# A change to a kernel

A Trainium2 kernel in Tile. Each change is traced through the code before it is run; then its result is given, and at the end why.

## The inputs

From the reference program:

~~~python
D_MODEL = 1024
BATCH = 1
SEQ = 1024
DEPTH = 1
HEAD_DIM = 64
N_ATTN_HEADS = 16
D_ATTN = N_ATTN_HEADS * HEAD_DIM
N_RWKV_HEADS = D_MODEL // HEAD_DIM
D_RWKV = N_RWKV_HEADS * HEAD_DIM
ROPE_DIM = HEAD_DIM // 4
ROPE_THETA = 500000.0
DILATED_GROUPS = ((128, 1), (512, 4), (2048, 16))
BLOCK = 128
DECAY_LORA = 64
ICLR_LORA = 64
GATE_LORA = 128
D_FF = -(-8 * D_MODEL // (3 * 256)) * 256
RMS_EPS = 1e-6
GN_EPS = 64e-5
N_BRANCHES = 2
D_SHIFTED = 3 * D_RWKV + DECAY_LORA + ICLR_LORA + GATE_LORA
D_IN_PROJ = 3 * D_ATTN + D_SHIFTED + N_BRANCHES * D_MODEL
kernel_name = "hybrid_dilated_attn_rwkv7_block"
_drawn_inputs = setup_inputs
def setup_inputs(seed: int = 0) -> dict:
    key = jax.random.key(seed)
    ks = jax.random.split(key, 22)
    f32 = jnp.float32
    L = DEPTH
    def nrm(k, shape, scale):
        return jax.random.normal(k, shape, f32) * scale
    return {
        "x": nrm(ks[0], (BATCH, SEQ, D_MODEL), 1.0),
        "norm_mix_g": 1.0 + nrm(ks[1], (L, D_MODEL), 0.02),
        "w_in": nrm(ks[2], (L, D_MODEL, D_IN_PROJ), D_MODEL ** -0.5),
        "shift_mu": jax.random.uniform(ks[3], (L, D_SHIFTED), f32),
        "decay_w0": jax.random.uniform(ks[4], (L, D_RWKV), f32, -6.0, 1.0),
        "decay_w2": nrm(ks[5], (L, DECAY_LORA, D_RWKV), 0.1 * DECAY_LORA ** -0.5),
        "iclr_a0": nrm(ks[6], (L, D_RWKV), 0.1),
        "iclr_a2": nrm(ks[7], (L, ICLR_LORA, D_RWKV), 0.1 * ICLR_LORA ** -0.5),
        "gate_g2": nrm(ks[8], (L, GATE_LORA, D_RWKV), GATE_LORA ** -0.5),
        "k_k": 0.85 + nrm(ks[9], (L, D_RWKV), 0.02),
        "k_a": 1.0 + nrm(ks[10], (L, D_RWKV), 0.02),
        "r_k": nrm(ks[11], (L, N_RWKV_HEADS, HEAD_DIM), 0.1),
        "ln_x_w": 1.0 + nrm(ks[12], (L, D_RWKV), 0.02),
        "ln_x_b": nrm(ks[13], (L, D_RWKV), 0.02),
        "proj_attn": nrm(ks[14], (L, D_ATTN, D_MODEL), D_ATTN ** -0.5),
        "proj_rwkv": nrm(ks[15], (L, D_RWKV, D_MODEL), D_RWKV ** -0.5),
        "w_out": nrm(ks[16], (L, D_MODEL, D_MODEL), D_MODEL ** -0.5),
        "norm_ffn_g": 1.0 + nrm(ks[17], (L, D_MODEL), 0.02),
        "ffn_w_gate": nrm(ks[18], (L, D_MODEL, D_FF), D_MODEL ** -0.5),
        "ffn_w_up": nrm(ks[19], (L, D_MODEL, D_FF), D_MODEL ** -0.5),
        "ffn_w_down": nrm(ks[20], (L, D_FF, D_MODEL), D_FF ** -0.5),
        "norm_final_g": 1.0 + nrm(ks[21], (D_MODEL,), 0.02),
    }
def setup_inputs(seed=0):
    import zlib
    import numpy as np
    out = dict(_drawn_inputs(seed))
    spreads = {}
    factors = {'norm_mix_g': 4.18,
     'decay_w2': 64.0,
     'iclr_a0': 4.132,
     'iclr_a2': 4.331,
     'k_k': 200.0,
     'k_a': 8.0,
     'ln_x_w': 200.0,
     'ln_x_b': 200.0,
     'norm_ffn_g': 31.512,
     'norm_final_g': 20.729}
    for name, (base, spread) in spreads.items():
        noise = np.random.default_rng([zlib.crc32(name.encode()), seed]).standard_normal(out[name].shape)
        drawn = base * np.exp(spread * noise) if base else spread * noise
        out[name] = __import__('jax').numpy.asarray(drawn.astype(out[name].dtype))
    for name, factor in factors.items():
        out[name] = (out[name] * factor).astype(out[name].dtype)
    return out
~~~

## The kernel

This version passes the check below. Parts that the changes do not touch are left out, as marked.

~~~python
from contextlib import ExitStack
import numpy as np
import concourse.bass as bass
import concourse.tile as tile
from concourse import mybir
from concourse.masks import make_identity
F32 = mybir.dt.float32
F32R = mybir.dt.float32r
BF16 = mybir.dt.bfloat16
AF = mybir.ActivationFunctionType
ALU = mybir.AluOpType
PSUM = bass.MemoryType.PSUM
P = 128
S = 1024
DM = 1024
KT = DM // P
NH = 16
HD = 64
NPAIR = NH // 2
HALF = 512
NF = 2816 // P
L = 64
NCH = HALF // L
NEG = -1.0e30
UNITS = ((0, 0), (1, 0), (0, 1), (1, 1))
LAG = 2
SOFT = 24 + 4 * LAG + 16
EG = 1.0
S0 = 0.3
# ... lines 30 to 36 stand in the diff
    half = 8
    inv = np.float32(500000.0) ** (-np.arange(half, dtype=np.float32) * np.float32(2.0 / 16))
    ang = np.arange(S, dtype=np.float32)[:, None] * inv.astype(np.float32)[None, :]
    cos, sin = np.cos(ang).astype(np.float32).T, np.sin(ang).astype(np.float32).T
    rc = np.ones((P, S), np.float32)
    rs = np.zeros((P, S), np.float32)
    for h in range(2):
        o = h * HD
        rc[o : o + 8] = cos
        rc[o + 8 : o + 16] = cos
        rs[o : o + 8] = -sin
        rs[o + 8 : o + 16] = sin
    d = 7 * P + np.arange(P)[:, None] - np.arange(S)[None, :]
# ... lines 50 to 70 left out
VECS = [
    ("norm_mix_g", 0, 8), ("shift_mu", 8, 26), ("decay_w0", 34, 8), ("iclr_a0", 42, 8),
    ("k_k", 50, 8), ("k_a", 58, 8), ("r_k", 66, 8), ("ln_x_w", 74, 8), ("ln_x_b", 82, 8),
# ... lines 74 to 77 left out
def chain_of(gens):
    for g in gens:
        yield from g
def mixed(*jobs):
    live = [[g, (e - s) / n, s + 0.5 * (e - s) / n] for g, n, s, e in jobs]
    while live:
# ... lines 84 to 90 left out
        yield j[0]
def run(*jobs, first_only=False):
    n = jobs[0][1]
    for g in mixed(*jobs):
        if g is jobs[0][0]:
            n -= 1
            if first_only and n == 0:
                return
class K:
    def __init__(self, ctx, tc, a):
# ... lines 101 to 104 left out
        self.dram = pool("dram", 1, space=bass.MemoryType.DRAM)
        self.hp = pool("h", 1)
        self.psg_ctx = ExitStack()
        self.psg = self.psg_ctx.enter_context(tc.tile_pool(name="psg", bufs=2, space=PSUM, reuse_waits="tile"))
    def setup(self, n0):
        nc, a = self.nc, self.a
        self.xt = [n0.tile([P, DM], F32, tag="xt", name=f"xt{i}", bufs=8) for i in range(8)]
        for i in range(4):
            nc.sync.dma_start(self.xt[i], a["x"][0, i * P : (i + 1) * P, :])
# ... lines 114 to 120 left out
        self.oka = self.const.tile([P, 8], F32, name="oka")
        nc.scalar.preload_act_table_set("sqrt_and_others")
        for names, eng in ((VECS[:1], nc.sync), (VECS[1:], nc.gpsimd)):
            rows = self.wp.tile([P, P], F32, tag="wraw", name=f"rows{len(names)}", bufs=3)
            nc.vector.memset(rows, 0.0)
            for n, o, c in names:
                src = a[n].rearrange("l (c p) -> (l c) p", p=P) if n != "r_k" else a[n].rearrange(
                    "l (c x) d -> (l c) (x d)", x=2)
                eng.dma_start(rows[o : o + c, :], src)
# ... lines 130 to 133 left out
        self.w_lora = self.weights(a["w_in"][0][:, C_LORA : C_LORA + P], "lora")
        for i in range(4, 8):
            nc.sync.dma_start(self.xt[i], a["x"][0, i * P : (i + 1) * P, :])
        mu = self.vec[:, 8:34]
        nc.vector.tensor_scalar(out=self.omu, in0=mu, scalar1=-1.0, scalar2=1.0, op0=ALU.mult, op1=ALU.add)
        ka = self.vec[:, V0["k_a"] : V0["k_a"] + 8]
        nc.vector.tensor_scalar(out=self.oka, in0=ka, scalar1=-1.0, scalar2=1.0, op0=ALU.mult, op1=ALU.add)
    def v(self, name, i):
        o = V0[name] + i
        return self.vec[:, o : o + 1]
    def rstd(self, pool, src, name):
        nc = self.nc
        junk = pool.tile([P, DM], F32, tag="nj", name=f"nj_{name}", bufs=1)
        st = pool.tile([P, 2], F32, tag="nst", name=f"nst_{name}", bufs=4)
        nc.scalar.activation(junk, src, AF.Square, accum_out=st[:, 0:1])
        nc.scalar.activation(st[:, 0:1], st[:, 0:1], AF.Sqrt, bias=self.eps[:, 0:1], scale=1.0 / DM)
# ... lines 150 to 153 left out
    def to_features(self, xs, dst, half, gname, psum):
        nc = self.nc
        hi, lo = dst
        for f in range(KT):
            pt = psum.tile([P, HALF], F32, tag="tr", name=f"trf_{gname}_{half}_{f}")
            for j in range(4):
                nc.tensor.transpose(pt[:, j * P : (j + 1) * P], xs[j][:, f * P : (f + 1) * P], self.ident)
# ... lines 161 to 164 left out
    def weights(self, src, name, lo_eng=None, pools=None):
        nc = self.nc
        src = src.rearrange("(k p) m -> p k m", p=P)
# ... lines 168 to 185 left out
    def gemm_steps(self, w, act, half, name, psum=None):
        nc = self.nc
        hi, lo = act[half]
        pg = (psum or self.psg).tile([P, HALF], F32, tag="g", name=f"pg_{name}_{half}")
# ... lines 190 to 198 left out
    def first_norm(self):
        nc, tc = self.nc, self.tc
        self.h = []
        with tc.tile_pool(name="n0", bufs=1) as pool, tc.tile_pool(name="n0p", bufs=3, space=PSUM) as ps:
            self.setup(pool)
            for half in range(2):
                xs = []
                for j in range(4):
                    i = half * 4 + j
                    xt = self.xt[i]
# ... lines 209 to 213 left out
    def attention(self, oa, fill, ob, pb):
        nc, tc, a = self.nc, self.tc, self.a
        with ExitStack() as ctx:
# ... lines 217 to 230 left out
            for pr in range(NPAIR):
                if pr + 1 < NPAIR:
                    ms = fill.get(pr, ())
# ... lines 234 to 239 left out
    def attn_gemm(self, pr):
        nc, sb, ps, h = self.nc, self.sb, self.ps, self.h
# ... lines 242 to 247 left out
                pt = ps.tile([P, HALF], F32, tag="pt", name=f"ptv{pr}_{u}", bufs=2)
# ... lines 249 to 256 left out
        for u in range(2):
            pg = yield from self.later(self.gemm_steps(w, h, u, f"v{pr}"), put)
# ... lines 259 to 263 left out
    def later(self, g, f):
# ... lines 265 to 272 left out
    def attn_qk(self, pr, kind, off):
        nc, sb, h, stk = self.nc, self.sb, self.h, self.stk
        w_in = self.a["w_in"][0]
        w = self.weights(w_in[:, off + pr * P : off + (pr + 1) * P], f"{kind}{pr}", nc.gpsimd)
        for u in range(2):
            nm = f"{kind}{pr}_{u}"
            cs = slice(u * HALF, (u + 1) * HALF)
            pg = yield from self.gemm_steps(w, h, u, nm)
# ... lines 281 to 292 left out
            for hh in range(2):
# ... lines 294 to 300 left out
                if kind == "q":
                    s2 = sb.tile([P, HALF], F32R, tag=f"sx{hh}", name=f"sx_{nm}_{hh}", bufs=3)
# ... lines 303 to 307 left out
    def attn_scores(self, pr, g, hh):
        nc, sb, ps, nbias, stk = self.nc, self.sb, self.ps, self.nbias, self.stk
        nm = f"{pr}_{g}_{hh}"
        probs = self.probs[pr, g, hh] = []
        for j in range(4):
# ... lines 313 to 319 left out
            for b in range(g + 1):
                n = min(HALF, nk - b * HALF)
                sc = ps.tile([P, HALF], F32, tag="sc", name=f"sc{nm}_{j}_{b}", bufs=3)
                kk = stk[pr, "k", hh, b][:, :n]
# ... lines 324 to 326 left out
                nc.vector.tensor_tensor_reduce(
                    out=pb[:, b * HALF : b * HALF + n], in0=sc[:, :n], in1=nbias[:, bo : bo + n],
                    scale=1.0, scalar=(3.0e38 if last is None else last), op0=ALU.add, op1=ALU.min,
# ... lines 330 to 339 left out
    def attn_values(self, pr, g, hh, oa):
        nc, sb, ps = self.nc, self.sb, self.ps
        nm = f"{pr}_{g}_{hh}"
        probs, vt = self.probs[pr, g, hh], self.vt[pr]
        if hh == 0:
            self.ob[g] = sb.tile([P, HALF], F32, tag="ob", name=f"ob{pr}_{g}", bufs=2)
        ob = self.ob[g]
# ... lines 347 to 349 left out
        for kb in range(nkb + LAG):
            if kb < nkb:
                j0 = max(0, kb - 4 * g)
                c0 = j0 * P
                pt = ps.tile([P, HALF], F32, tag="pt", name=f"pt{nm}_{kb}", bufs=2)
# ... lines 355 to 358 left out
                nc.scalar.copy(ph[:, c0:], pt[:, c0:])
# ... lines 360 to 366 left out
            yield
        A = hh * HD
        nc.scalar.copy(ob[A : A + HD], po[HD:P])
        nc.vector.tensor_tensor(out=ob[A : A + HD], in0=po[0:HD], in1=ob[A : A + HD], op=ALU.add)
        if hh == 1:
            nc.sync.dma_start(oa[pr * P : (pr + 1) * P, g * HALF : (g + 1) * HALF], ob)
    def attn_soft(self, pr, oa):
        for i, (g, hh) in enumerate(UNITS):
# ... lines 375 to 377 left out
            elif pr + 1 < NPAIR:
# ... lines 379 to 381 left out
            jobs = [(self.attn_values(pr, g, hh, oa), nv, 0.0, 1.0)]
            if nxt:
                jobs.append((nxt, 4, s0, e0))
            yield from mixed(*jobs)
    def shifted(self, sb, pg, i, u, prev, tag, nm, bufs):
        nc = self.nc
        tmp = self.wp.tile([P, HALF + 1], F32, tag="sh", name=f"sh_{nm}", bufs=2)
        if u == 0:
            nc.vector.memset(tmp[:, 0:1], 0.0)
        else:
            nc.vector.tensor_copy(tmp[:, 0:1], prev[:, HALF : HALF + 1])
        nc.scalar.activation(tmp[:, 1:], pg, AF.Copy, scale=self.v("shift_mu", i))
        xm = sb.tile([P, HALF], F32, tag=tag, name=f"xm_{nm}", bufs=bufs)
        nc.vector.scalar_tensor_tensor(out=xm, in0=pg, scalar=self.omu[:, i : i + 1], in1=tmp[:, 0:HALF],
                                       op0=ALU.mult, op1=ALU.add)
        return xm, tmp
    def lora(self, sd, ad, gd):
        nc, a, h, sb = self.nc, self.a, self.h, self.rb
        w_in = a["w_in"][0]
        R = (slice(0, HD), slice(HD, P))
        w2, g2 = (sb.tile([P, DM], F32, tag="uv", name=n, bufs=2) for n in ("w2", "g2"))
# ... lines 403 to 405 left out
        whh = sb.tile([P, 2, DM], F32R, tag="ab", name="whh", bufs=2)
        wll = sb.tile([P, DM], F32R, tag="bk", name="wll", bufs=1)
        ghi, glo = (sb.tile([P, DM], F32R, tag="bkt", name=n, bufs=2) for n in ("ghi", "glo"))
        for i, A in enumerate(R):
            for B in R:
                nc.scalar.copy(whh[B, i, :], w2[A])
            nc.vector.tensor_tensor(out=wll[A], in0=w2[A], in1=whh[A, i, :], op=ALU.subtract)
        nc.scalar.copy(ghi, g2)
        nc.vector.tensor_tensor(out=glo, in0=g2, in1=ghi, op=ALU.subtract)
        la, gl = [], []
        for dst, nm, c0, i, tag in ((la, "lora", C_LORA, 24, "rk"), (gl, "glo", C_GLO, 25, "tt")):
            w = self.w_lora if dst is la else self.weights(w_in[:, c0 : c0 + P], nm)
            prev = None
            for u in range(2):
                pg = yield from self.gemm_steps(w, h, u, nm)
                xm, prev = self.shifted(sb, pg, i, u, prev, tag, f"{nm}{u}", 2)
                x2 = sb.tile([P, 2, HALF], F32R, tag=("aab" if dst is la else "sv"), name=f"{nm}x{u}", bufs=2)
                if dst is la:
                    nc.scalar.activation(xm[R[0]], xm[R[0]], AF.Tanh)
                    for j, (A, B) in enumerate((R, R[::-1])):
                        nc.scalar.copy(x2[A, j, :], xm[A])
                        nc.vector.tensor_tensor(out=x2[B, j, :], in0=xm[A], in1=x2[A, j, :], op=ALU.subtract)
                else:
                    nc.scalar.activation(xm, xm, AF.Sigmoid)
                    nc.scalar.copy(x2[:, 0, :], xm)
                    nc.vector.tensor_tensor(out=x2[:, 1, :], in0=xm, in1=x2[:, 0, :], op=ALU.subtract)
                dst.append(x2)
                yield
        n = 0
        for pr in range(NPAIR):
            ms = slice(pr * P, (pr + 1) * P)
            for u in range(2):
                cs = slice(u * HALF, (u + 1) * HALF)
                x, y = la[u], gl[u]
                for kind, dst, bias, parts in (
                    ("w", sd, "decay_w0", ((whh[:, 0, ms], x[:, 0, :]), (wll[R[0], ms], x[R[0], 0, :]))),
                    ("a", ad, "iclr_a0", ((whh[:, 1, ms], x[:, 1, :]), (wll[R[1], ms], x[R[1], 1, :]))),
                    ("g", gd, None, ((ghi[:, ms], y[:, 0, :]), (ghi[:, ms], y[:, 1, :]), (glo[:, ms], y[:, 0, :]))),
                ):
                    pg = self.rp.tile([P, HALF], F32, tag=("pm", "lv", "pm", "st")[n % 4], name=f"pl{kind}{pr}_{u}",
                                      bufs=2 - n % 2)
                    for i, (lhs, rhs) in enumerate(parts):
                        nc.tensor.matmul(pg, lhs, rhs, start=(i == 0), stop=(i == len(parts) - 1))
                    t = sb.tile([P, HALF], F32, tag=("am", "gg", "sy", "sg")[n % 4], name=f"lt{kind}{pr}_{u}", bufs=1)
                    if bias:
                        self.last_sigmoid = nc.scalar.activation(t, pg, AF.Sigmoid, bias=self.v(bias, pr))
                    else:
                        nc.vector.tensor_copy(t, pg)
                    nc.sync.dma_start(dst[ms, cs], t)
                    n += 1
                yield
    def rwkv(self, sd, ad, gd, ob, first, fill):
        nc, tc, a = self.nc, self.tc, self.a
        with ExitStack() as ctx:
            pool = lambda n, b, **k: ctx.enter_context(tc.tile_pool(name=n, bufs=b, reuse_waits="tile", **k))
            self.rc, self.rb = pool("rc", 1), pool("rb", 1)
            self.rp = pool("rp", 1, space=PSUM)
            self.gmask = self.rc.tile([P, P], F32, name="gmask")
            self.bones = self.rc.tile([P, P], F32R, name="bones")
            self.cent = self.rc.tile([P, P], F32, name="cent")
            self.reset = self.rc.tile([P, HALF], BF16, name="reset")
            self.off16 = self.rc.tile([P, L], F32, name="off16")
            nc.sync.dma_start(self.gmask, a["c_gmask"])
            nc.sync.dma_start(self.cent, a["c_bones"])
            nc.gpsimd.dma_start(self.reset, a["c_reset"])
            nc.sync.dma_start(self.off16, a["c_off16"])
            nc.vector.tensor_copy(self.bones, self.cent)
            nc.vector.scalar_tensor_tensor(out=self.cent, in0=self.cent, scalar=-1.0 / HD, in1=self.ident,
                                           op0=ALU.mult, op1=ALU.add)
# ... lines 475 to 498 stand in the diff
                    jobs.append((self.rwkv_pre(n + 1), 11, 0.0, 1.0))
                if n + 2 < N:
                    jobs.append((self.rwkv_feat(n + 2, dd), 3, 0.4, 1.0))
                run(*jobs)
    def rwkv_gemm(self, pr, kinds):
        nc, a, sb = self.nc, self.a, self.rb
        h = self.h
        for kind in kinds:
            i0 = {"r": 0, "k": 8, "v": 16}[kind]
            c0 = C_SH + (i0 + pr) * P
            w = self.weights(a["w_in"][0][:, c0 : c0 + P], f"s{kind}{pr}", nc.gpsimd)
# ... lines 510 to 517 stand in the diff
        c0 = C_GA + m * P
        w = self.weights(self.a["w_in"][0][:, c0 : c0 + P], f"sg{m}", nc.gpsimd)
        for u in range(2):
            pg = yield from self.gemm_steps(w, self.h, u, f"sg{m}")
            t = self.wp.tile([P, HALF], F32, tag="sh", name=f"gt{m}_{u}", bufs=2)
            nc.scalar.copy(t, pg)
            nc.sync.dma_start(self.gates[m * P : (m + 1) * P, u * HALF : (u + 1) * HALF], t)
            yield
    def head_sums(self, src, nm):
        nc, sb = self.nc, self.rb
        hi = sb.tile([P, HALF], F32R, tag="hsh", name=f"hsh_{nm}", bufs=1)
        lo = sb.tile([P, HALF], F32R, tag="hsl", name=f"hsl_{nm}", bufs=1)
        nc.scalar.copy(hi, src)
        nc.vector.tensor_tensor(out=lo, in0=src, in1=hi, op=ALU.subtract)
        pss = self.rp.tile([P, HALF], F32, tag="st", name=f"pm{nm}", bufs=1)
        nc.tensor.matmul(pss, self.bones, hi, start=True, stop=False)
        nc.tensor.matmul(pss, self.bones, lo, start=False, stop=True)
        return pss
    def rsqrt(self, x, nm):
        nc, sb = self.nc, self.rb
        y = sb.tile([P, HALF], F32, tag="hsh", name=f"rq_{nm}", bufs=1)
        t = sb.tile([P, HALF], F32, tag="hsl", name=f"rt_{nm}", bufs=1)
        nc.scalar.activation(y, x, AF.Ln)
        nc.scalar.activation(y, y, AF.Exp, scale=-0.5)
# ... lines 542 to 564 stand in the diff
        A_.activation(pt[:, :, 1:], ch(sg), AF.Exp, scale=-DECAY)
# ... lines 566 to 582 stand in the diff
        yield
# ... lines 584 to 602 stand in the diff
            STT(out=ab[A, :, hh, 0, :], in0=ch(kk)[A], scalar=-1.0, in1=pt[A, :, 0:L], op0=ALU.mult, op1=ALU.mult)
            TT(out=ab[A, :, hh, 1, :], in0=ch(r)[A], in1=pt[A, :, 1:], op=ALU.mult)
            TT(out=bk[A, :, hh, :], in0=ch(at)[A], in1=ch(pi)[A], op=ALU.mult)
            TT(out=bk[A, :, 1 - hh, :], in0=ch(k)[A], in1=ch(pi)[A], op=ALU.mult)
        yield
        aab = f("aab", 2, [P, NCH, 2, L])
        for q in range(2):
            q4 = slice(4 * q, 4 * q + 4)
            gs = [pm(f"g{q}{hh}", [P, 4, P]) for hh in range(2)]
            for j in range(4):
                for hh, A, _ in heads:
                    T_.matmul(gs[hh][:, j, :], bk[A, 4 * q + j].rearrange("p i t -> p (i t)"),
                              ab[A, 4 * q + j, hh].rearrange("p i t -> p (i t)"), start=True, stop=True)
            m4 = self.gmask.unsqueeze(1).broadcast_to([P, 4, P])
            for hh, A, B in heads:
                TT(out=aab[A, q4].rearrange("p j i t -> p j (i t)"), in0=gs[hh][A], in1=m4[A], op=ALU.mult)
                dst = ab[B, q4, hh].rearrange("p j i t -> p j (i t)")
                A_.copy(dst, gs[hh][B])
                nc.gpsimd.tensor_tensor(out=dst, in0=dst, in1=m4[B], op=ALU.mult)
        yield
        d1 = self.dram.tile([NCH, 65 * P], F32, tag="d1", name=f"d1_{nm}", bufs=2)
        d2 = self.dram.tile([2, L, 16, 16], F32, tag="d2", name=f"d2_{nm}", bufs=2)
        for hh, A, _ in heads:
            o = hh * 65 * L
            nc.sync.dma_start(d1[:, o : o + L * L].rearrange("c (s t) -> s c t", t=L), aab[A, :, 0, :])
        a16 = f("a16", 1, [L, 16, 16])
        diag = bass.AP(tensor=d1.tensor, offset=d1.offset, ap=[[65 * 16, L], [L, 16], [1, 16]])
        nc.sync.dma_start(a16, diag)
# ... lines 631 to 641 stand in the diff
        for par, src in ((0, H0), (1, H1)):
            for hh, _, B in heads:
                A_.copy(sv[B, par::2, hh, :], pv[src, :, hh, :])
                A_.copy(uv[B, par::2, hh, :], pv[src, :, hh, :])
        bkt = f("bkt", 2, [P, NCH, P])
        for b in range(2):
            pk = pm(f"bk{b}", [P, 4, P])
            for x in range(4):
                T_.transpose(pk[:, x, :], bk[:, 4 * b + x].rearrange("p i t -> p (i t)"), self.ident)
# ... lines 651 to 657 stand in the diff
        tp, tm = f("t16", 1, [L, 2, 16, 16]), f("t16m", 1, [L, 16, 16])
        t16 = tp[:, 0]
        nc.gpsimd.memset(t16, 0.0)
        nc.gpsimd.memset(t16.rearrange("p i j -> p (i j)")[:, ::17], 1.0)
        for j in range(15):
            n_, m_ = 15 - j, j + 1
            TT(out=tm[:, :n_, :m_], in0=a16[:, j, j + 1 :].unsqueeze(2).broadcast_to([L, n_, m_]),
               in1=t16[:, j : j + 1, :m_].broadcast_to([L, n_, m_]), op=ALU.mult)
            TT(out=t16[:, j + 1 :, :m_], in0=t16[:, j + 1 :, :m_], in1=tm[:, :n_, :m_], op=ALU.add)
        V.tensor_copy(tp[:, 1], t16.rearrange("p i j -> p j i"))
        nc.sync.dma_start(d2.rearrange("t x i j -> x t (i j)"), tp.rearrange("x t i j -> x t (i j)"))
        td, tdt = f("td", 1, [P, NCH, 4, 16]), f("tdt", 1, [P, NCH, 4, 16])
        for i, (dst, eng) in enumerate(((td, nc.gpsimd), (tdt, nc.vector))):
            cmp_ = f(f"cmp{i}", 1, [P, NCH, 16])
            nc.sync.dma_start(cmp_, d2[i].rearrange("(c x) i j -> (x i) c j", c=NCH))
            eng.tensor_tensor(out=dst, in0=cmp_.unsqueeze(2).broadcast_to([P, NCH, 4, 16]),
                              in1=self.blk16.unsqueeze(1).unsqueeze(3).broadcast_to([P, NCH, 4, 16]), op=ALU.mult)
        td, tdt = (t.rearrange("p c b j -> p c (b j)") for t in (td, tdt))
        yield
        am = f("am", 1, [P, NCH, L])
        nc.gpsimd.tensor_tensor(out=am, in0=aab[:, :, 0, :],
                                in1=self.off16.unsqueeze(1).broadcast_to([P, NCH, L]), op=ALU.mult)
        wt = am
        tt = f("tt", 2, [P, NCH, L])
        pw = lv("w", [P, NCH, L])
        for c in range(NCH):
            for hh, A, _ in heads:
# ... lines 685 to 691 stand in the diff
            for hh in range(2):
                R = Q[2 * hh]
                T_.matmul(pw[R, c, :], tdt[R, c, 0:32], wt[R, c, 0:32], start=True, stop=True)
        for hh in range(2):
            R = Q[2 * hh]
            TT(out=ta[R], in0=pw[R], in1=td[R, :, 0:32], op=ALU.add)
        pw = lv("tt", [P, NCH, L])
        for c in range(NCH):
            for hh, A, _ in heads:
                T_.matmul(pw[A, c, :], wt[A, c, :], tdt[A, c, :], start=True, stop=True)
        TT(out=tt, in0=pw, in1=tdt, op=ALU.add)
        yield
        w2 = f("w2", 1, [P, NCH, 32])
        pw = lv("w2", [P, NCH, 32])
        for c in range(NCH):
            for hh in range(2):
                R, R1 = Q[2 * hh], Q[2 * hh + 1]
                T_.matmul(pw[R1, c, :], aab[R, c, 0, 32:64], ta[R, c, :], start=True, stop=True)
        for hh in range(2):
            A_.copy(w2[Q[2 * hh + 1]], pw[Q[2 * hh + 1]])
        pw = lv("t2", [P, NCH, 32])
        for c in range(NCH):
            for hh in range(2):
                R, R1 = Q[2 * hh], Q[2 * hh + 1]
                T_.matmul(pw[R, c, :], w2[R1, c, :], tt[R1, c, 32:64], start=True, stop=True)
        for hh in range(2):
            A_.copy(tt[Q[2 * hh], :, 32:64], pw[Q[2 * hh]])
        self.unit[n] = dict(ab=ab, aab=aab, tt=tt, sv=sv, uv=uv, bkt=bkt, rk=rk, pt=pt)
# ... lines 720 to 767 stand in the diff
        pvr = self.head_sums(sq, f"var_{nm}")
# ... lines 769 to 778 stand in the diff
        for u, (hi, lo) in enumerate(halves):
            for k in range(KT):
                pool, tag, b = bufs[n % len(bufs)]
                n += 1
                raw = pool.tile([P, HALF], F32, tag=tag, name=f"or{src.tensor.name}{u}_{k}", bufs=b)
                nc.sync.dma_start(raw, src[k * P : (k + 1) * P, u * HALF : (u + 1) * HALF])
                nc.scalar.copy(hi[:, k, :], raw)
                nc.vector.tensor_tensor(out=lo[:, k, :], in0=raw, in1=hi[:, k, :], op=ALU.subtract)
                if k % 2:
                    yield
    def proj_rwkv(self, ob, pb):
        nc = self.nc
        act = [self.act("ob", u) for u in range(2)]
        yield from self.load_act(ob, act, ((self.wp, "wraw", 3), (self.sb, "rt", 2)))
        for m in range(KT):
            ms = slice(m * P, (m + 1) * P)
            w = self.weights(self.a["proj_rwkv"][0][:, ms], f"pb{m}")
            for u in range(2):
                pg = yield from self.gemm_steps(w, act, u, f"pb{m}")
                t = self.wp.tile([P, HALF], F32, tag="sh", name=f"pbt{m}_{u}", bufs=2)
                nc.vector.tensor_copy(t, pg)
                nc.sync.dma_start(pb[ms, u * HALF : (u + 1) * HALF], t)
                yield
    def merge(self, x1, oa, pb, rest):
        nc, tc, a = self.nc, self.tc, self.a
        NQ = 4
        W = DM // NQ
        wq = []
        def w_quarter(pool, q):
            hi, lo = (pool.tile([P, KT, W], F32R, tag=x, name=f"wo{x}{q}") for x in ("woh", "wol"))
            for k in range(0, KT, 2):
                raw = self.wp.tile([P, 2, W], F32, tag="wraw", name=f"wor{q}_{k}", bufs=3)
                src = a["w_out"][0][k * P : (k + 2) * P, q * W : (q + 1) * W]
                nc.sync.dma_start(raw, src.rearrange("(k p) m -> p k m", p=P))
                nc.scalar.copy(hi[:, k : k + 2, :], raw)
# ... lines 814 to 818 left out
        with pool("woa", 1) as wa, pool("mgq", 2, space=PSUM) as ps:
            with pool("mg", 2) as sb, pool("oa", 1) as op:
                oact = [[op.tile([P, KT, HALF], F32R, name=f"oa{x}{u}") for x in ("hi", "lo")] for u in range(2)]
                for _ in chain_of([self.load_act(oa, oact, [(sb, x, 2) for x in ("sga", "sgb")]), rest]):
# ... lines 823 to 826 left out
                for m in range(KT):
                    ms = slice(m * P, (m + 1) * P)
# ... lines 829 to 833 left out
                    for u in range(2):
                        cs = slice(u * HALF, (u + 1) * HALF)
                        sa, sg = (sb.tile([P, HALF], F32, tag=x, name=f"{x}{m}_{u}") for x in ("sga", "sgb"))
                        t = self.wp.tile([P, HALF], F32, tag="sh", name=f"pbl{m}_{u}", bufs=2)
                        nc.sync.dma_start(t, pb[ms, cs])
                        nc.sync.dma_start(sg, self.gates[DM + m * P : DM + (m + 1) * P, cs])
                        nc.sync.dma_start(sa, self.gates[ms, cs])
                        nc.scalar.activation(sg, sg, AF.Sigmoid)
                        nc.scalar.activation(sa, sa, AF.Sigmoid)
                        nc.gpsimd.tensor_tensor(out=t, in0=t, in1=sg, op=ALU.mult)
                        pg = self.gemm(w, oact, u, f"pa{m}")
                        nc.vector.tensor_tensor(out=sa, in0=pg, in1=sa, op=ALU.mult)
                        nc.vector.tensor_tensor(out=sa, in0=sa, in1=t, op=ALU.add)
                        hi, lo = macts[u]
                        nc.scalar.copy(hi[:, m, :], sa)
                        nc.vector.tensor_tensor(out=lo[:, m, :], in0=sa, in1=hi[:, m, :], op=ALU.subtract)
            with pool("wob", NQ - 1) as wb:
                for q in range(1, NQ):
                    w_quarter(wb, q)
                for q, (whi, wlo) in enumerate(wq):
                    for i in range(8):
                        mhi, mlo = macts[i // 4]
                        ts_ = slice(i % 4 * P, (i % 4 + 1) * P)
                        pt = ps.tile([P, W], F32, tag="wo", name=f"wo{q}_{i}", bufs=3)
# ... lines 858 to 862 left out
                        dst = x1[:, i, q * W : (q + 1) * W]
                        nc.vector.tensor_tensor(out=dst, in0=pt, in1=dst, op=ALU.add)
    def second_norm(self, rp, x1):
        tc, nc = self.tc, self.nc
        acts, raws = [], {}
        with tc.tile_pool(name="n2", bufs=1, side="right", reuse_waits="tile") as pool, \
                tc.tile_pool(name="n2p", bufs=3, space=PSUM, reuse_waits="tile") as ps:
            for half in range(2):
                xs = []
                for j in range(4):
                    i = half * 4 + j
                    r = self.rstd(pool, x1[:, i, :], f"y{i}")
                    xt = pool.tile([P, DM], F32, tag="xt", name=f"yt{i}", bufs=5)
                    nc.vector.tensor_scalar(out=xt, in0=x1[:, i, :], scalar1=r, scalar2=None, op0=ALU.mult)
                    nc.gpsimd.dma_start(self.x1d[i * P : (i + 1) * P, :], x1[:, i, :])
                    xs.append(xt)
                hi, lo = self.act("h2", half)
                acts.append((hi, lo))
                for f in range(KT):
                    pt = ps.tile([P, HALF], F32, tag="tr", name=f"trf_norm_ffn_g_{half}_{f}")
                    for j in range(4):
                        nc.tensor.transpose(pt[:, j * P : (j + 1) * P], xs[j][:, f * P : (f + 1) * P], self.ident)
                    g = self.v("norm_ffn_g", f)
                    raw = rp[half][:, f % rp[half].shape[1], :]
                    if half == 0 or f < KT // 2:
                        nc.vector.tensor_scalar(out=raw, in0=pt, scalar1=g, scalar2=None, op0=ALU.mult)
                        nc.scalar.activation(hi[:, f, :], pt, AF.Copy, scale=g)
                        nc.vector.tensor_tensor(out=lo[:, f, :], in0=raw, in1=hi[:, f, :], op=ALU.subtract)
                        raws[half, f] = raw
                    else:
                        nc.scalar.activation(hi[:, f, :], pt, AF.Copy, scale=g)
                        nc.vector.scalar_tensor_tensor(out=lo[:, f, :], in0=pt, scalar=g, in1=hi[:, f, :],
                                                       op0=ALU.mult, op1=ALU.subtract)
        return acts, raws
    def second_sums(self, xp, sp4, s3, acts, raws, ss):
# ... lines 898 to 903 left out
        for k in range(H):
            a11, a12, a21 = raws[0, k], raws[0, k + H], raws[1, k]
            s1, s2 = ss[:, k % 2 * 2, :], ss[:, k % 2 * 2 + 1, :]
# ... lines 907 to 915 left out
    def split(self, src, hi, lo, eng=None):
# ... lines 917 to 919 left out
    def ffn(self, xp, x1, out):
        nc, tc, a = self.nc, self.tc, self.a
        V, T_ = nc.vector, nc.tensor
# ... lines 923 to 928 left out
        PRODS = (("A11", "B11", 0), ("S2", "T2", 1), ("A12", "B21", 0), ("S3", "T3", 1), ("S1", "T1", 0),
                 ("A22", "T4", 1), ("S4", "B22", 0))
        TI = {"T1": 0, "T3": 1, "T4": 2, "T2": 3}
        wdn = a["ffn_w_down"][0]
        def down_raw(p, j, home):
# ... lines 934 to 937 left out
            if wn in TI:
                src = td[j][TI[wn]]
            else:
                r0, c0 = 2 * j + (wn[1] == "2"), int(wn[2] == "2")
                src = wdn[r0 * P : (r0 + 1) * P, c0 * HALF : (c0 + 1) * HALF]
# ... lines 943 to 945 left out
        with ExitStack() as ctx:
# ... lines 947 to 955 left out
            ps = ctx.enter_context(pool("ffq", 6, space=PSUM))
            ft = lambda tag, nm, bufs: sb.tile([P, HALF], F32, tag=tag, name=nm, bufs=bufs)
            def finish(j, f):
                s1, s2, s3, s4 = (ft("fs", f"fs{x}_{j}", 4) for x in "1234")
# ... lines 960 to 967 left out
            def down_sums(j):
                w = sw.tile([P, 2, 2, HALF], F32, tag="wr", name=f"wd{j}", bufs=4)
                src = a["ffn_w_down"][0][2 * j * P : (2 * j + 2) * P, :]
# ... lines 971 to 978 left out
            def load(j):
                r = {}
                for kind, name in (("g", "ffn_w_gate"), ("u", "ffn_w_up")):
                    t = r[kind] = sw.tile([P, KT, 2, P], F32, tag="wr", name=f"w{kind}{j}", bufs=4)
                    src = a[name][0][:, 2 * j * P : (2 * j + 2) * P]
# ... lines 984 to 988 left out
            for x in range(2):
# ... lines 990 to 992 left out
                for u in range(2):
                    t = f[f"A{u + 1}{x + 1}"] = ft("gf", f"gf0_{x}_{u}", 6)
                    pg = self.gemm(wg, acts, u, f"fg{x}")
                    nc.scalar.activation(t, pg, AF.Silu)
                    pu = self.gemm(wu, acts, u, f"fu{x}")
# ... lines 998 to 1014 left out
            ORDER = (("A11", "B11", "a"), ("S2", "T2", "b"), ("A12", "B21", "a"), ("S3", "T3", "c"), ("S1", "T1", "d"),
# ... lines 1016 to 1019 left out
            def prep(j, p, kind):
# ... lines 1021 to 1042 left out
                src = {"B11": b11, "B21": b21, "B22": b22, "T1": t1, "T2": t2, "T3": b12, "T4": t2}[ORDER[p][1]]
# ... lines 1044 to 1047 left out
            def products(j, p, kind):
# ... lines 1049 to 1051 left out
                first = p in (0, 1, 3, 4)
# ... lines 1053 to 1056 left out
                for k in range(H):
                    for lw, rx in ((whi, ahi), (whi, alo), (wlo, ahi)):
                        T_.matmul(pm, lw[:, k, :], rx[:, k, :], start=(first and n == 0), stop=(n == 3 * H - 1),
                                  skip_group_check=True)
                        n += 1
                return pm
            def evacuate(j, p, kind, pm):
# ... lines 1064 to 1083 left out
                else:
                    dst, add, name = {4: ("u3", "u3", "A22"), 5: ("c21", "u2", "A21"), 6: ("u2", "u2", "A12")}[p]
# ... lines 1086 to 1103 left out
        with ExitStack() as ctx:
            up = ctx.enter_context(pool("fu", 1))
            sb = ctx.enter_context(pool("fw", 1))
            ps = ctx.enter_context(pool("fo", 8, space=PSUM))
# ... lines 1108 to 1168 left out
            for s in range(-LEAD, len(seq)):
# ... lines 1170 to 1180 left out
                b, first = PRODS[p][2], p in (0, 1, 3, 4)
# ... lines 1182 to 1194 left out
def block(ctx, tc, a, out):
    k = K(ctx, tc, a)
    d = {n: k.dram.tile([DM, S], F32, name=n) for n in ("oa", "ob", "pb", "sd", "ad", "gd")}
    k.gates = k.dram.tile([2 * DM, S], F32, name="gates")
# ... lines 1199 to 1227 left out
~~~

## The check

Each version is built for the chip and then run in the instruction-level simulator with its race detector on. The run must end, and the outputs must be finite and agree with the reference within bounds. A version can fail by a data race, a semaphore race, a deadlock, NaN or inf, wrong values, a read of memory that it has not written, or a refusal by the build. The simulator fills memory that was never written with NaN and refuses most reads of bytes that still belong to an earlier tile. Tile gives a tile its slot at its first write; tiles of one tag take their slots in the order in which the code first writes them, while other ready work may be reordered; a deadlock over slots is found when the kernel is built.

## Change 1, to the kernel above

~~~diff
--- before.py
+++ after.py
@@ -30,7 +30,7 @@
 S1 = 0.7
 SE = 0.6
 PB = (4, 4)
-GATES = ((0, 1, 2), {1: (3,), 3: (4,), 5: (5,), 7: (6,), 9: (7,), 11: (8,), 13: (9,), 14: (10, 11), 15: (12, 13, 14)}, {7: (15,)})
+GATES = ((), {0: (0,), 2: (1,), 4: (2,), 6: (3,), 8: (4,), 10: (5,), 12: (6, 7), 13: (8, 9), 14: (10, 11), 15: (12, 13, 14)}, {7: (15,)})
 DECAY = float(np.exp(np.float64(-0.5)))
 C_K, C_V, C_SH, C_LORA, C_GLO, C_GA, C_GB = 1024, 2048, 3072, 6144, 6272, 6400, 7424
 def host_constants():
@@ -475,24 +475,26 @@
             self.blk16 = self.rc.tile([P, 4], F32, name="blk16")
             nc.sync.dma_start(self.blk16, a["c_blk16"])
             self.xm, self.svs, self.unit, self.feat = {}, {}, {}, {}
+            self.xd = {x: self.dram.tile([DM, S], F32, name=f"xd{x}") for x in "rkv"}
             dd = (sd, ad)
             N = 2 * NPAIR
             gates = lambda ms: [self.gate_gemm(m) for m in ms]
-            run((chain_of([self.lora(sd, ad, gd), self.rwkv_gemm(0, "krv")]), 1, 0.0, 1.0))
+            run((chain_of([self.lora(sd, ad, gd), self.rwkv_gemm(0, "k"), self.rwkv_gemm(1, "k")]), 1, 0.0, 1.0))
             with tc.issue_after(self.last_sigmoid.ins):
                 pre = nc.scalar.preload_act_table_set("natural_log_exp_and_others")
             with tc.issue_after(pre.ins):
-                run((chain_of([self.rwkv_feat(0, dd), self.rwkv_pre(0)]), 14, 0.0, 1.0), (self.rwkv_feat(1, dd), 3, 0.5, 1.0),
-                    (chain_of(gates(first)), 9 * len(first), 0.0, 1.0))
+                run((self.rwkv_feat(0, dd, "k"), 3, 0.1, 0.5), (self.rwkv_pre(0), 11, 0.6, 1.0), (self.rwkv_feat(1, dd), 3, 0.7, 1.0),
+                    (chain_of([self.rwkv_gemm(0, "rv"), self.rwkv_gemm(1, "rv")]), 36, 0.0, 0.6),
+                    (chain_of(gates(first)), 9 * len(first) + 1, 0.6, 1.0))
+            later = [(q, x) for q in range(2, NPAIR) for x in "krv"]
             for n in range(N):
-                pr, u = n // 2, n % 2
                 ms = fill.get(n, ())
-                f = gates(ms)
-                nf = 9 * len(ms)
-                if pr + 1 < NPAIR:
-                    f.insert(0, self.rwkv_gemm(pr + 1, "v" if u else "kr"))
-                    nf += 9 if u else 18
-                jobs = [(self.rwkv_chain(n, gd, ob), 26, 0.0, 1.0)]
+                k = 1 + n % 2
+                f = [self.rwkv_gemm(*x) for x in later[:k]]
+                later = later[k:]
+                f += gates(ms)
+                nf = 9 * len(f)
+                jobs = [(self.rwkv_chain(n, gd, ob), 15, 0.0, 1.0)]
                 if f:
                     jobs.append((chain_of(f), nf, 0.0, 1.0 if nf > 9 else 0.6))
                 if n + 1 < N:
@@ -510,8 +512,8 @@
             prev = None
             for u in range(2):
                 pg = yield from self.gemm_steps(w, h, u, f"s{kind}{pr}")
-                self.xm[kind, pr, u], prev = self.shifted(sb, pg, i0 + pr, u, prev, f"xm{kind}", f"{kind}{pr}_{u}",
-                                                          3 if kind == "k" else 2)
+                xm, prev = self.shifted(sb, pg, i0 + pr, u, prev, "xs", f"{kind}{pr}_{u}", 1)
+                nc.sync.dma_start(self.xd[kind][pr * P : (pr + 1) * P, u * HALF : (u + 1) * HALF], xm)
                 yield
     def gate_gemm(self, m):
         nc = self.nc
@@ -542,23 +544,35 @@
         nc.scalar.activation(t, y, AF.Square)
         nc.vector.scalar_tensor_tensor(out=t, in0=x, scalar=-0.5, in1=t, op0=ALU.mult, op1=ALU.mult)
         nc.vector.scalar_tensor_tensor(out=x, in0=t, scalar=1.5, in1=y, op0=ALU.add, op1=ALU.mult)
-    def rwkv_feat(self, n, dd):
+    def block_of(self, d, n):
+        pp, qd = n // 4, n % 4
+        W = HALF // 2
+        return d[2 * pp * P : (2 * pp + 2) * P, qd * W : (qd + 1) * W].rearrange("(x p) t -> p x t", x=2)
+    def loaded(self, n, kinds):
+        for x in kinds:
+            t = self.xm[x, n] = self.rb.tile([P, HALF], F32, tag=f"xm{x}", name=f"xm{x}_{n}", bufs=2)
+            self.nc.sync.dma_start(t.rearrange("p (x t) -> p x t", x=2), self.block_of(self.xd[x], n))
+    def rwkv_feat(self, n, dd, kinds="krv"):
         nc, sb, ps = self.nc, self.rb, self.rp
         V, A_, T_ = nc.vector, nc.scalar, nc.tensor
-        pr, u = n // 2, n % 2
-        nm = f"{pr}_{u}"
-        ms, cs = slice(pr * P, (pr + 1) * P), slice(u * HALF, (u + 1) * HALF)
+        pp, qd = n // 4, n % 4
+        nm = f"{pp}_{qd}"
+        src = lambda d: self.block_of(d, n)
         f = lambda tag, bufs=1, shape=None: sb.tile(shape or [P, HALF], F32, tag=tag, name=f"{tag}_{nm}", bufs=bufs)
         pm = lambda n, shape=None: ps.tile(shape or [P, HALF], F32, tag="pm", name=f"pm{n}_{nm}", bufs=2)
         H0, H1 = slice(0, L), slice(L, P)
         heads = ((0, H0, H1), (1, H1, H0))
-        col = lambda n: self.v(n, pr)
+        col = lambda n, x: self.v(n, 2 * pp + x)
         ch = lambda t: t.rearrange("p (c t) -> p c t", t=L)
         TT, STT, TS = V.tensor_tensor, V.scalar_tensor_tensor, V.tensor_scalar
         sd, ad = dd
         sg, at = f("sg"), f("at", 2)
-        nc.sync.dma_start(sg, sd[ms, cs])
-        nc.sync.dma_start(at, ad[ms, cs])
+        xs = (slice(0, HALF // 2), slice(HALF // 2, HALF))
+        halves = lambda t: t.rearrange("p (x t) -> p x t", x=2)
+        nc.sync.dma_start(halves(sg), src(sd))
+        nc.sync.dma_start(halves(at), src(ad))
+        self.loaded(n, kinds)
+        k = self.xm["k", n]
         V.tensor_tensor_scan(sg, self.reset, sg, 0.0, op0=ALU.mult, op1=ALU.add)
         pt = f("pt", 3, [P, NCH, L + 1])
         V.memset(pt[:, :, 0:1], 1.0)
@@ -566,17 +580,20 @@
         pi = f("pi", 2)
         A_.activation(pi, sg, AF.Exp, scale=DECAY)
         yield
-        k = self.xm["k", pr, u]
         sq = f("sq")
-        A_.activation(sq, k, AF.Square, scale=col("k_k"))
+        for x, c in enumerate(xs):
+            A_.activation(sq[:, c], k[:, c], AF.Square, scale=col("k_k", x))
         pss = self.head_sums(sq, f"ss_{nm}")
         TS(out=sq, in0=pss, scalar1=1e-24, scalar2=None, op0=ALU.max)
         yield
         self.rsqrt(sq, f"ss_{nm}")
         kk = f("kk", 2)
-        STT(out=kk, in0=k, scalar=col("k_k"), in1=sq, op0=ALU.mult, op1=ALU.mult)
+        for x, c in enumerate(xs):
+            STT(out=kk[:, c], in0=k[:, c], scalar=col("k_k", x), in1=sq[:, c], op0=ALU.mult, op1=ALU.mult)
         ka = sq
-        A_.activation(ka, at, AF.Identity, scale=col("k_a"), bias=self.oka[:, pr : pr + 1])
+        for x, c in enumerate(xs):
+            A_.activation(ka[:, c], at[:, c], AF.Identity, scale=col("k_a", x),
+                          bias=self.oka[:, 2 * pp + x : 2 * pp + x + 1])
         TT(out=k, in0=k, in1=ka, op=ALU.mult)
         TT(out=at, in0=at, in1=kk, op=ALU.mult)
         self.feat[n] = (pt, pi, kk, at)
@@ -584,19 +601,20 @@
     def rwkv_pre(self, n):
         nc, sb, ps = self.nc, self.rb, self.rp
         V, A_, T_ = nc.vector, nc.scalar, nc.tensor
-        pr, u = n // 2, n % 2
-        nm = f"{pr}_{u}"
-        ms, cs = slice(pr * P, (pr + 1) * P), slice(u * HALF, (u + 1) * HALF)
+        pp, qd = n // 4, n % 4
+        nm = f"{pp}_{qd}"
+        src = lambda d: self.block_of(d, n)
         f = lambda tag, bufs=1, shape=None: sb.tile(shape or [P, HALF], F32, tag=tag, name=f"{tag}_{nm}", bufs=bufs)
         pm = lambda n, shape=None: ps.tile(shape or [P, HALF], F32, tag="pm", name=f"pm{n}_{nm}", bufs=2)
         H0, H1 = slice(0, L), slice(L, P)
         heads = ((0, H0, H1), (1, H1, H0))
-        col = lambda n: self.v(n, pr)
+        col = lambda n, x: self.v(n, 2 * pp + x)
         ch = lambda t: t.rearrange("p (c t) -> p c t", t=L)
         TT, STT, TS = V.tensor_tensor, V.scalar_tensor_tensor, V.tensor_scalar
         lv = lambda n, shape: ps.tile(shape, F32, tag="lv", name=f"lv{n}_{nm}", bufs=1)
-        r, k = (self.xm[x, pr, u] for x in "rk")
         pt, pi, kk, at = self.feat[n]
+        self.loaded(n, [x for x in "rv" if (x, n) not in self.xm])
+        r, k, v = (self.xm[x, n] for x in "rkv")
         ab = f("ab", 2, [P, NCH, 2, 2, L])
         bk = f("bk", 1, [P, NCH, 2, L])
         for hh, A, _ in heads:
@@ -631,11 +649,10 @@
         yield
         sv = sb.tile([P, NCH, 2, L], F32, tag="sv", name=f"sv_{nm}", bufs=2)
         self.svs[n] = sv
-        if u == 0:
-            nc.gpsimd.memset(sv[0:L, 0, 0, :], 0.0)
-            nc.gpsimd.memset(sv[L:P, 0, 1, :], 0.0)
+        if qd == 0:
+            nc.gpsimd.memset(sv[0:L, 0::4, 0, :], 0.0)
+            nc.gpsimd.memset(sv[L:P, 0::4, 1, :], 0.0)
         uv = f("uv", 2, [P, NCH, 2, L])
-        v = self.xm["v", pr, u]
         pv = pm("vt", [P, 4, 2, L])
         for q in range(4):
             T_.matmul(pv[:, q].rearrange("p h d -> p (h d)"), v[:, q * P : (q + 1) * P], self.cent, start=True, stop=True)
@@ -651,7 +668,9 @@
             A_.copy(bkt[:, 4 * b : 4 * b + 4, :], pk)
         yield
         rk = f("rk", 2)
-        STT(out=rk, in0=r, scalar=col("r_k"), in1=k, op0=ALU.mult, op1=ALU.mult)
+        for x in range(2):
+            c = slice(x * HALF // 2, (x + 1) * HALF // 2)
+            STT(out=rk[:, c], in0=r[:, c], scalar=col("r_k", x), in1=k[:, c], op0=ALU.mult, op1=ALU.mult)
         pb = self.head_sums(rk, f"bonus_{nm}")
         TT(out=rk, in0=pb, in1=v, op=ALU.mult)
         yield
@@ -685,7 +704,7 @@
                 T_.matmul(pw[A, c, :], am[A, c, :], td[A, c, :], start=True, stop=True)
         A_.copy(wt, pw)
         yield
-        ta = f("ta", 1, [P, NCH, 32])
+        ta = f("a16", 1, [P, NCH, 32])
         Q = [slice(32 * i, 32 * i + 32) for i in range(4)]
         pw = lv("ta", [P, NCH, 32])
         for c in range(NCH):
@@ -720,48 +739,61 @@
     def rwkv_chain(self, n, gd, ob):
         nc, sb, ps = self.nc, self.rb, self.rp
         V, A_, T_ = nc.vector, nc.scalar, nc.tensor
-        pr, u = n // 2, n % 2
-        nm = f"{pr}_{u}"
-        ms, cs = slice(pr * P, (pr + 1) * P), slice(u * HALF, (u + 1) * HALF)
+        pp, qd = n // 4, n % 4
+        nm = f"{pp}_{qd}"
+        src = lambda d: self.block_of(d, n)
         f = lambda tag, bufs=1, shape=None: sb.tile(shape or [P, HALF], F32, tag=tag, name=f"{tag}_{nm}", bufs=bufs)
         pm = lambda n, shape=None: ps.tile(shape or [P, HALF], F32, tag="pm", name=f"pm{n}_{nm}", bufs=2)
         H0, H1 = slice(0, L), slice(L, P)
         heads = ((0, H0, H1), (1, H1, H0))
-        col = lambda n: self.v(n, pr)
+        col = lambda n, x: self.v(n, 2 * pp + x)
         TT, STT, TS = V.tensor_tensor, V.scalar_tensor_tensor, V.tensor_scalar
         ab, aab, tt, sv, uv, bkt, rk, pt = (self.unit[n][x] for x in "ab aab tt sv uv bkt rk pt".split())
         gt = f("gg")
-        nc.sync.dma_start(gt, gd[ms, cs])
+        nc.sync.dma_start(gt.rearrange("p (x t) -> p x t", x=2), src(gd))
         py = ps.tile([P, HALF], F32, tag="py", name=f"py_{nm}", bufs=1)
-        cp = lambda n: ps.tile([P, HALF], F32, tag="ch", name=f"ch{n}_{nm}", bufs=1)
-        for c in range(NCH):
+        cp = lambda n: ps.tile([P, 2, L], F32, tag="ch", name=f"ch{n}_{nm}", bufs=1)
+        NC = NCH // 2
+        for c in range(NC):
+            both = [(x, x * NC + c) for x in range(2)]
             px = cp(f"x{c}")
-            for hh, A, _ in heads:
-                T_.matmul(px[A, 0:L], ab[:, c, hh, 0, :], sv[:, c, hh, :], start=True, stop=True)
-            xt = f("xt", 2, [P, L])
-            A_.copy(xt, px[:, 0:L])
+            for x, cx in both:
+                for hh, A, _ in heads:
+                    T_.matmul(px[A, x, :], ab[:, cx, hh, 0, :], sv[:, cx, hh, :], start=True, stop=True)
+            xt = f("xt", 1, [P, 2, L])
+            A_.copy(xt, px)
             yield
             pu = cp(f"u{c}")
-            for hh, A, _ in heads:
-                T_.matmul(pu[A, 0:L], tt[A, c, :], xt[A], start=True, stop=True)
-            V.tensor_copy(uv[H0, c, 0, :], pu[H0, 0:L])
-            A_.copy(uv[H1, c, 1, :], pu[H1, 0:L])
+            for x, cx in both:
+                for hh, A, _ in heads:
+                    T_.matmul(pu[A, x, :], tt[A, cx, :], xt[A, x, :], start=True, stop=True)
+            V.tensor_copy(uv[H0, c::NC, 0, :], pu[H0])
+            A_.copy(uv[H1, c::NC, 1, :], pu[H1])
             yield
-            if not (u == 1 and c == NCH - 1):
-                nsv, ncx = (sv, c + 1) if c < NCH - 1 else (self.svs[n + 1], 0)
-                s2 = f("s2", 1, [P, L])
+            if not (qd == 3 and c == NC - 1):
+                s2 = f("s2", 1, [P, 2, L])
                 for hh, A, _ in heads:
-                    A_.activation(s2[A], sv[A, c, hh, :], AF.Copy, scale=pt[A, c, L : L + 1])
+                    nc.gpsimd.tensor_tensor(out=s2[A], in0=sv[A, c::NC, hh, :],
+                                            in1=pt[A, c::NC, L : L + 1].broadcast_to([L, 2, L]), op=ALU.mult)
                 pd = cp(f"d{c}")
+                for x, cx in both:
+                    for hh, A, _ in heads:
+                        T_.matmul(pd[A, x, :], bkt[:, cx, A], uv[:, cx, hh, :], start=True, stop=True)
+                for x, cx in both:
+                    nsv, ncx = (sv, cx + 1) if c < NC - 1 else (self.svs[n + 1], x * NC)
+                    for hh, A, _ in heads:
+                        STT(out=nsv[A, ncx, hh, :], in0=pd[A, x, :], scalar=pt[A, cx, L : L + 1], in1=s2[A, x, :],
+                            op0=ALU.mult, op1=ALU.add)
+                yield
+        for part in range(2):
+            for c in range(NCH):
                 for hh, A, _ in heads:
-                    T_.matmul(pd[A, 0:L], bkt[:, c, A], uv[:, c, hh, :], start=True, stop=True)
-                for hh, A, _ in heads:
-                    STT(out=nsv[A, ncx, hh, :], in0=pd[A, 0:L], scalar=pt[A, c, L : L + 1], in1=s2[A],
-                        op0=ALU.mult, op1=ALU.add)
-            for hh, A, _ in heads:
-                y = py[A, c * L : c * L + L]
-                T_.matmul(y, sv[:, c, hh, :], ab[:, c, hh, 1, :], start=True, stop=False)
-                T_.matmul(y, uv[A, c, hh, :], aab[A, c, 1, :], start=False, stop=True)
+                    y = py[A, c * L : c * L + L]
+                    if part == 0:
+                        T_.matmul(y, sv[:, c, hh, :], ab[:, c, hh, 1, :], start=(c == 0), stop=False, skip_group_check=True)
+                    else:
+                        T_.matmul(y, uv[A, c, hh, :], aab[A, c, 1, :], start=False, stop=(c == NCH - 1),
+                                  skip_group_check=True)
             yield
         sq = f("sy")
         A_.activation(sq, py, AF.Square)
@@ -769,10 +801,12 @@
         A_.activation(sq, pvr, AF.Identity, scale=1.0 / HD, bias=self.eps[:, 1:2])
         self.rsqrt(sq, f"var_{nm}")
         TT(out=sq, in0=py, in1=sq, op=ALU.mult)
-        A_.activation(sq, sq, AF.Identity, scale=col("ln_x_w"), bias=col("ln_x_b"))
+        for x in range(2):
+            c = slice(x * HALF // 2, (x + 1) * HALF // 2)
+            A_.activation(sq[:, c], sq[:, c], AF.Identity, scale=col("ln_x_w", x), bias=col("ln_x_b", x))
         TT(out=sq, in0=sq, in1=rk, op=ALU.add)
         TT(out=sq, in0=sq, in1=gt, op=ALU.mult)
-        nc.sync.dma_start(ob[ms, cs], sq)
+        nc.sync.dma_start(src(ob), sq.rearrange("p (x t) -> p x t", x=2))
     def load_act(self, src, halves, bufs):
         nc = self.nc
         n = 0
~~~

### Trace

1. The hunks in order:
   - `GATES`: gate chunks move out of the opening run into later units.
   - `rwkv`: new DRAM tiles `xd` for r, k, v; a new opening schedule; a list `later` doled out `k = 1 + n % 2` per unit; chain count 26 becomes 15.
   - `rwkv_gemm`: `xm` now goes to tag "xs" (bufs 1) and by DMA to `xd`.
   - New `block_of` and `loaded` (tags xmr, xmk, xmv, bufs 2).
   - `rwkv_feat`: a unit becomes two pairs by a 256-token quarter; scalars are applied per half.
   - `rwkv_pre`: the same indexing, sv zeroing of chunks 0 and 4, per-half `rk`, and `ta` under tag "a16".
   - `rwkv_chain`: two chunks per step, `s2` on GpSimd, y matmuls moved after the state loop, halved scalars, strided store.

2. Gates. The old and new tables each name chunks 0 to 15 once: the new fill holds 0..14 and the attention dict holds 15. With `first = ()` the chain is empty with count 1, so `(e - s) / n` does not divide by zero. The lines of `mixed` that handle an exhausted generator are partly left out.

3. Unit geometry. For n, `pp, qd = n // 4, n % 4`. `block_of` takes rows `2 * pp * P : (2 * pp + 2) * P`, which are pairs 2pp and 2pp+1, and columns qd*256 to qd*256+256. n=0 covers pairs 0 and 1, columns 0:256; n=4 covers pairs 2 and 3, columns 0:256; n=15 covers pairs 6 and 7, columns 768:1024. The tile view `p (x t)` is [128, 2, 256], which matches. The leading DMA dim is the partition, as the SBUF side needs.

4. Opening run. Is k of pairs 0 and 1 in DRAM before feat(0)? The first `run` drives `rwkv_gemm(0, "k")` and `rwkv_gemm(1, "k")` to the end, so yes. The r and v gemms are given a count of 36 over 0.0 to 0.6; the last falls no later than 35.5/36*0.6, about 0.592. `rwkv_pre(0)` starts near 0.6 + 0.4*0.5/11, about 0.618, and feat(1) near 0.7 + 0.3*0.5/3 = 0.75. Its test `if (x, n) not in self.xm` loads r and v there. Pairs 0 and 1 are complete before being read.

5. `later`. Its order is (2,k), (2,r), (2,v), (3,k), (3,r), (3,v), (4,k), and so on: 18 entries. The loop takes `later[:k]` with k = 1, 2, 1, 2:
   - n=0: (2,k)
   - n=1: (2,r), (2,v)
   - n=2: (3,k)
   - n=3: (3,r), (3,v)

   Does everything reach `xd` before feat(4)? The retained line `jobs.append((self.rwkv_feat(n + 2, dd), 3, 0.4, 1.0))` puts feat(4) inside n=2, with the default `kinds="krv"`. Its `self.loaded(n, kinds)` stands before its first yield, so all three reads are traced at about 0.5 of that run.

6. feat(4) reads. `block_of(self.xd["k"], 4)` needs pairs 2 and 3. (3,k) falls within the first nine of the count of 18 in n=2 (`ms` is (1,), nf = 18, end 1.0), done by about 0.47, ahead of 0.5. So k closes, narrowly. For "r" and "v", rows 3P:4P, columns 0:256 of `xd["r"]` and `xd["v"]` are read too. Their only writer is the `nc.sync.dma_start(self.xd[kind][...], xm)` in `rwkv_gemm(3, "r")` and `rwkv_gemm(3, "v")`. Those generators are run only in the `run` of n=3, after the whole run of n=2.

7. Can anything supply those bytes? `self.xd` is one tile per kind, and the earlier writes cover rows 0:3P only. Tile tracks the order in which the code issues accesses, so the later write waits behind the read instead of feeding it. The test in `rwkv_pre` does not reload, because `("r", 4)` is already in `self.xm`. So half of xmr_4 and of xmv_4 comes from never-written DRAM. At n=3 `rwkv_pre(4)` uses r in `TT(out=ab[A, :, hh, 1, :], in0=ch(r)[A], ...)` and v in the `pv` matmuls. The same holds for feat(8) in n=6 and feat(12) in n=10: cumulative entries by n=6 are 10, which again reach only (5,k) of pair 5.

8. Rotation of xm tags with bufs 2. During n, pre(n+1) reads k(n+1) while feat(n+2) writes k(n+2). The chain uses only `rk` and not k, so two slots suffice.

9. State handoff. With 15 steps the chain hands c=3 to `self.svs[n + 1]` in its 12th segment, about 11.5/15 = 0.77. pre(n+1) sets `self.svs[n]` in its fourth, about 3.5/11 = 0.32. Key and tile exist. The targets `x * NC` are chunks 0 and 4, which agree with the memset at `0::4` for qd 0, and qd 3 hands nothing on.

10. `py`. At c=0 head 0 writes partitions 0:64 with start, clearing that bank's bits on quadrants 0 and 1; head 1 clears quadrants 2 and 3. Chunks 1 to 7 of part 0 find clear bits and overwrite; part 1 finds them set and adds. The Trainium skill's PSUM page describes this idiom: `first_mm` only on the first matmul in a bank and quadrant, later groups in disjoint columns. The groups here are disjoint columns of 64, and 8*64 fp32 is one 2 KiB bank. This is sound.

11. `s2` on GpSimd reads `sv` and `pt`, both SBUF, with [64, 2, 64] shapes; no PSUM operand is involved. `px`, `pu`, `pd` are [128, 2, 64]; each region is one start/stop matmul, so a later clear of bits loses no data.

12. `ta` in tag "a16": [P, 8, 32] fp32 is 1 KiB per partition, equal to [64, 16, 16]. The last read of `a16` is in the t16 loop, written earlier in code, so the slot frees. The SBUF total cannot be formed from the printed lines.

13. Weighing. The new arithmetic, the PSUM groups and the handoff hold. The refill rate does not: feat(4) needs six gemms finished by the middle of n=2, and only four are. The read of unwritten rows of `xd["r"]` and `xd["v"]` is fixed by code order, so it occurs on every schedule. The forecast is a failure at that read; NaN in the unit-4 tensors would be its direct consequence.

Verdict before the run: it reads memory that it has not written, or goes out of bounds (chance of passing: 4 in 100).

### Result

The version produced NaN or inf.

~~~text
NonfiniteError: xdr_332 has 32768 nan elements, 50%
~~~

## Trying a fix

Steps 6 and 7 found this: xdr_332 is the DRAM tile of r. Its 32768 NaN elements are 128 rows by 256 columns, the pair-3 half of unit 4's 65536-element read. Six refills must be finished before n=2, so the counts of n=0 and n=1 must be raised.

~~~diff
--- before.py
+++ after.py
@@ -490,5 +490,5 @@
             for n in range(N):
                 ms = fill.get(n, ())
-                k = 1 + n % 2
+                k = 3 if n < 2 else 1 + n % 2
                 f = [self.rwkv_gemm(*x) for x in later[:k]]
                 later = later[k:]
~~~

Completed refills are 3, 6, 7, 9, 10, 12, 13, 15, 16, 18 for n=0 to 9. Thus 6, 12 and 18 stand before feat(4), feat(8) and feat(12), in runs n=2, 6 and 10. No tile is added, so space is unchanged. The remaining risk is a second fault hidden by the NaN, in the opening's left-out step counts or the new chain arithmetic; both looked sound where printed. Chance of passing: 86 in 100.

The patched version passed the check.

The run confirms that the count line alone closes the fault; the patched version was not run on a chip. It cures it, giving up the even spread: n=0 now holds three refills and gate chunk 0. "Must" is too strong: feat(4) loads at about 0.5 of n=2. Another cure passes "k" to `self.rwkv_feat(n + 2, dd)`, since `rwkv_pre` loads absent r and v, and takes two refills in each of n=0, 1 and 2; that follows from the printed counts and was not run.

## Why change 1 failed

A read of a DRAM tile gets only what writes earlier in the code's order have stored; Tile makes a later write wait behind it. Before the change, `self.xm[kind, pr, u]` was a kept tile and pair pr+1 was refilled within pair pr's two units, so each consumer followed its producer. A chip would be harmed: by the code's order the load precedes the write, so the unit would use whatever those rows held (not run).

The trace in hindsight. The forecast of a failure at that read was right, though the verdict named a read of unwritten memory and the run reported NaN, which step 13 gave as the direct consequence. Steps 5 to 7 decided it.

The result bears out step 6's closing of k, since r is named. The margin was wider than step 6 says: unit 4 reads only columns 0:256, which the `u = 0` pass of (3,k) stores before its second pass. For the same reason step 13 is too strict in saying that feat(4) needs six gemms finished: of pairs 2 and 3 it needs only the `u = 0` passes. The figure of 0.47 rests on nine steps per gemm, and `gemm_steps` is partly left out, as is `mixed`, on which steps 4 and 9 lean.

One gap: in n=3, (3,v) comes after (3,r), the second of two gemms, while unit 5 loads at about 0.5, so v of pair 3 is likely also unwritten there. The patched version has it done by n=1.

To carry over. When a value moves from a kept tile to a DRAM buffer filled on a schedule, count the cumulative producers at the first step of each consumer that prefetches, for every row block that one read spans.
